# A change to a kernel

A Trainium2 kernel in raw Bass. Each change is traced through the code before it is run; then its result is given, and at the end why.

## The inputs

From the reference program:

~~~python
D_MODEL = 1024
BATCH = 1
SEQ = 512
DEPTH = 1
SSD_EXPAND = 2
SSD_D_INNER = SSD_EXPAND * D_MODEL
SSD_HEAD_DIM = 64
SSD_HEADS = SSD_D_INNER // SSD_HEAD_DIM
SSD_GROUPS = 4
SSD_HEADS_PER_GROUP = SSD_HEADS // SSD_GROUPS
SSD_STATE = 128
SSD_CONV = 4
SSD_CHUNK = 128
SSD_CONV_CH = SSD_D_INNER + 2 * SSD_GROUPS * SSD_STATE
SSD_DT_MIN = 0.001
SSD_DT_MAX = 0.1
DA_HEAD_DIM = 64
DA_HEADS = D_MODEL // (2 * DA_HEAD_DIM)
DA_V_DIM = 2 * DA_HEAD_DIM
DA_WIDTH = DA_HEADS * 2 * DA_HEAD_DIM
Q_BLOCK = 128
N_BRANCH = 2
D_FF = 2816
EPS = 1e-6
IN_SIZES = [SSD_D_INNER, SSD_CONV_CH, SSD_HEADS, DA_WIDTH, DA_WIDTH, DA_WIDTH, N_BRANCH * D_MODEL]
D_IN_PROJ = sum(IN_SIZES)
IN_SPLITS = np.cumsum(IN_SIZES)[:-1].tolist()
GDN_HEADS = 8
GDN_DK = 128
GDN_DV = 128
GDN_CONV = 4
GDN_CHUNK = 64
DSA_HEADS = 8
DSA_KV_HEADS = 2
DSA_DH = 128
IDX_HEADS = 8
IDX_DIM = 64
TOPK_MAX = 256
FFN_CONV = 3
GDN_QK_W = GDN_HEADS * GDN_DK
GDN_V_W = GDN_HEADS * GDN_DV
def setup_inputs(seed=0):
    out = dict(first_inputs(seed))
    for name, value in second_inputs(seed + 1).items():
        if name != "x":
            out[name + "_2"] = value
    return out
def setup_inputs(seed=0):
    import zlib
    import numpy as np
    out = dict(_drawn_inputs(seed))
    spreads = {}
    factors = {'gate_b': 7.844,
     'ssd_conv_b': 3.274,
     'ffn2_post_g': 2.987,
     'norm1_g_2': 5.691,
     'gdn_norm_g_2': 8.0,
     'idx_k_norm_g_2': 8.0,
     'branch_gate_b_2': 8.0,
     'norm2_g_2': 15.345,
     'ffn_conv_b_2': 29.912,
     'final_g_2': 23.83}
    for name, (base, spread) in spreads.items():
        noise = np.random.default_rng([zlib.crc32(name.encode()), seed]).standard_normal(out[name].shape)
        drawn = base * np.exp(spread * noise) if base else spread * noise
        out[name] = __import__('jax').numpy.asarray(drawn.astype(out[name].dtype))
    for name, factor in factors.items():
        out[name] = (out[name] * factor).astype(out[name].dtype)
    return out
~~~

## The kernel

This version passes the check below. Parts that the changes do not touch are left out, as marked.

~~~python
from contextlib import ExitStack
import numpy as np
import concourse.bass as bass
from concourse import mybir
F = mybir.dt.float32
R = mybir.dt.float32r
ALU = mybir.AluOpType
ACT = mybir.ActivationFunctionType
AX = mybir.AxisListType
L = 512
T4 = 4
KB = 8
# ... lines 13 to 28 left out
HALF = (slice(0, 64), slice(64, 128))
# ... lines 30 to 41 left out
    at = 0
# ... lines 43 to 65 left out
    def take(self):
        if not self.left:
            raise RuntimeError("out of " + self.name)
        b, after = self.left.pop(0)
        return Page(b, after, self)
    def take_of(self, bufs):
        i = [any(b is x for x in bufs) for b, _ in self.left].index(True)
        b, after = self.left.pop(i)
# ... lines 74 to 76 left out
        self.b, self.after, self.pool, self.t = b, after, pool, []
    def __getitem__(self, k):
        return self.b[k]
    def release(self, *signals):
        self.pool.left.append((self.b, list(signals)))
# ... lines 82 to 88 left out
    def wait_ge(self, sem, value):
        if self.seen.get(sem.name, 0) < value:
            self.e.wait_ge(sem, value)
            self.seen[sem.name] = value
def costs(s):
    k, w = s["kind"], s.get("i", 0) + 1
    if k == "mm":
        return [("PE", 0.68 * len(s["xs"]), "pe_gemm.mm")]
# ... lines 97 to 101 left out
    if k == "lead":
        return [("PE", 0.36 * sum(len(ks) for i, half, ks in s["units"]), "pe_gemm.mm", 2)]
    if k == "mm_half":
        return [("PE", 0.36 * len(s["xs"]), "pe_gemm.mm")]
    if k == "conv":
        return [("ACT", 0.7), ("DVE", 0.78 * (s["taps"] - 1), "dve_conv.tap", s["taps"] - 1)]
    if k == "keep":
        return [("PE", 0.92 * s["n"])]
    if k == "rstd":
        return [("PE", 0.9 * len(s["src"]), "pe_norm.sum"), ("ACT Ln", 0.7, "act_norm.ln"), ("ACT Exp", 0.63, "act_norm.r")]
    if k == "rstd_split":
        return [("PE", 0.47, "pe_norm.sum"), ("ACT Ln", 0.7, "act_norm.ln"), ("ACT Exp", 0.63, "act_norm.r")]
# ... lines 114 to 117 left out
    if k == "att_front":
        return [("PE", 0.33 * w), ("DVE", 0.4 + 0.27 * w), ("ACT Exp", 0.5 + 0.22 * w, "act_att.P", 1)]
# ... lines 120 to 122 left out
    if k == "pv_turn":
        return [("PE", 0.1 + 0.11 * w, "pe_att.turn"), ("ACT", 0.2 + 0.09 * w, "act_att.A")]
    if k == "pv_mul":
        return [("PE", 0.25 * w, "pe_att.pv"), ("ACT", 0.28, "act_att.o")]
    if k == "ix_score":
        return [("PE", 0.2 * w, "pe_idx.score", 1), ("ACT", 0.4 + 0.22 * w), ("DVE", 0.2 + 0.32 * w, "dve_idx.score", 1)]
# ... lines 129 to 132 left out
    if k == "sp_front":
        return [("PE", 0.14 * w), ("DVE", 0.2 + 0.135 * w), ("ACT Exp", 0.4 + 0.11 * w, "act_spa.P")]
    if k == "sp_soft":
        return [("DVE", 0.25 + 0.09 * (s["f"]["i"] + 1), "dve_spa.P")]
    if k == "gdn_fold" and s["lev"] == 5:
        return [("PE", 1.07), ("DVE", 0.69, "dve_gdn.U")]
    return COSTS.get(k, ())
COSTS = {
    "product": [("PE", 1.44, "pe_gemm.mm")], "act_split": [("ACT", 0.62), ("DVE", 0.69, "dve_ffn.lo")],
# ... lines 142 to 144 left out
    "fast_copy": [("ACT", 0.4, "act_fast.copy")], "fast_silu": [("ACT Silu", 0.4, "act_fast.silu")],
    "fast_add": [("DVE", 0.42, "dve_fast.add")], "fast_mul": [("DVE", 0.69, "dve_fast.prod")],
    "silu_ev": [("ACT Silu", 0.63, "act_ev.out")], "tanh_ev": [("ACT Tanh", 0.63, "act_ev.out")],
    "conv_silu": [("ACT Silu", 0.63, "act_conv.silu")], "silu_z": [("ACT Silu", 0.63, "act_ev.z")],
    "scale": [("DVE", 0.62, "dve_norm.scaled")], "norm_x": [("DVE", 5.4, "dve_norm.x", 7)],
    "norm_u": [("ACT", 0.6), ("DVE", 5.0, "dve_norm.lo", 7)], "lead_all": [("PE", 17.0, "pe_gemm.mm", 2)],
    "half_ev": [("ACT", 0.6, "act_ev.out")], "qkv_ev": [("ACT", 0.6, "act_ev.out")],
    "half_add": [("DVE", 0.69, "dve_ev.add")], "gate_mul": [("DVE", 0.69, "dve_ev.gate")],
    "zg_mul": [("DVE", 0.69, "dve_ev.zg")],
    "sum4": [("DVE", 0.66, "dve_norm.sum4", n) for n in range(3)],
    "gate": [("DVE", 0.69, "dve_ssd.gate", n) for n in range(4)],
    "gate_out": [("DVE", 0.75, "dve_out.x"), ("ACT", 0.62, "act_out.hi")],
    "att_out": [("DVE", 0.75, "dve_out.x"), ("ACT", 0.62, "act_out.hi")],
    "merge1": [("DVE", 1.4, "dve_out.x"), ("ACT", 0.62, "act_out.hi")],
    "merge2": [("DVE", 1.4, "dve_out.x"), ("ACT", 0.62, "act_out.hi")],
    "out_lo": [("DVE", 0.69, "dve_out.lo")],
    "dt": [("DVE", 0.5, "dve_ssd.dt")],
    "soft_a": [("DVE", 0.7), ("ACT Exp", 0.63, "act_soft.e")],
    "soft_b": [("DVE", 0.42), ("DVE", 0.7), ("ACT Ln", 0.63), ("ACT Exp", 0.63, "act_soft.inv")],
    "soft_c": [("DVE", 2.1, "dve_soft.s6")],
    "decay": [("ACT Exp", 0.2), ("DVE", 1.7, "dve_ssd.scan"), ("ACT", 0.62, "act_ssd.achi")],
    "decay_lo": [("DVE", 0.69, "dve_ssd.aclo")],
    "decay_turn": [("PE", 1.6, "pe_ssd.decay"), ("DVE", 0.9, "dve_ssd.alast"), ("ACT Exp", 0.25), ("DVE", 0.3),
                   ("ACT Exp", 0.3, "act_ssd.ddec")],
    "ssd_x": [("PE", 0.44, "pe_ssd.x"), ("DVE", 0.69, "dve_ssd.x")],
    "ssd_cb": [("PE", 0.44), ("PE", 1.2, "pe_ssd.cb"), ("ACT", 2.4, "act_ssd.Y", 3), ("ACT", 0.6, "act_ssd.BN"),
               ("DVE", 0.69, "dve_ssd.CB")],
    "ssd_dec": [("DVE", 0.69, "dve_ssd.dec", n) for n in range(3)],
    "ssd_front": [("PE", 0.23), ("ACT Exp", 1.1, "act_ssd.E")],
    "ssd_mask": [("DVE", 0.75, "dve_ssd.E")],
    "ssd_state": [("PE", 3.2, "pe_ssd.state", 3), ("ACT", 0.6, "act_ssd.state"), ("DVE", 1.4, "dve_ssd.state", 2),
                  ("DVE", 1.4, "dve_ssd.state", 3)],
    "ssd_from": [("PE", 1.3, "pe_ssd.off"), ("ACT Exp", 0.65, "act_ssd.EA"), ("DVE", 0.56, "dve_ssd.EA"), ("DVE", 0.56, "dve_ssd.off")],
    "ssd_y": [("PE", 1.03, "pe_ssd.y"), ("DVE", 0.69, "dve_ssd.y")],
    "turn_v": [("PE", 0.45, "pe_att.turn_v"), ("ACT", 0.6, "act_att.V")],
    "narrow": [("DVE", 0.9), ("ACT Sigmoid", 0.63), ("DVE", 0.45, "dve_gdn.copy")],
    "narrow_scan": [("ACT Exp", 0.2), ("DVE", 2.9, "dve_gdn.nar")],
    "narrow_turn": [("PE", 4.1, "pe_gdn.iw"), ("ACT Exp", 2.2, "act_gdn.cols", 1), ("ACT", 0.6, "act_gdn.iw")],
    "l2": [("DVE", 0.75, "dve_gdn.l2")],
    "gdn_decay": [("PE", 1.0), ("DVE", 0.69, "dve_gdn.seg"), ("DVE", 0.43), ("ACT Exp", 0.65, "act_gdn.gm")],
    "gdn_att": [("PE", 3.1), ("DVE", 2.1, "dve_gdn.AT"), ("DVE", 0.7, "dve_gdn.att")],
    "gdn_turn_k": [("PE", 0.9), ("DVE", 1.4, "dve_gdn.kd", 0), ("DVE", 1.4, "dve_gdn.kd", 1)],
    "gdn_turn_v": [("PE", 0.9), ("DVE", 0.7, "dve_gdn.vb", 0), ("DVE", 0.7, "dve_gdn.vb", 1)],
    "gdn_seed": [("DVE", 1.4, "dve_gdn.U0"), ("DVE", 0.66, "dve_gdn.A", 0), ("DVE", 0.66, "dve_gdn.A", 1)],
    "gdn_seed_turn": [("PE", 1.15), ("ACT", 0.6, "act_gdn.T")],
    "gdn_level": [("PE", 1.07, "pe_gdn.Y"), ("ACT", 0.6, "act_gdn.Y"), ("DVE", 0.5, "dve_gdn.mask")],
# ... lines 191 to 198 stand in the diff
    "ik_mean": [("PE", 0.9), ("DVE", 0.69, "dve_idx.mean")], "ik_norm": [("DVE", 0.75, "dve_idx.ik")],
}
class Dry:
    def __getattr__(self, name):
        return self.op
    def op(self, *a, **k):
        return self
def build(nc, d, out):
    ctx = ExitStack()
    sems = {}
    def sem(name):
        if name not in sems:
            sems[name] = ctx.enter_context(nc.semaphore("s_" + name))
        return sems[name]
    def sb(stack, name, shape, dt=F):
        return stack.enter_context(nc.sbuf_tensor(name, shape, dt))
    par = sb(ctx, "par", [128, NPAR])
    onesc = sb(ctx, "onesc", [128, 4, 128])
    small = sb(ctx, "small", [128, 1024])
    hT = sb(ctx, "hT", [128, KB, L])
    with ExitStack() as ph:
        raw = sb(ph, "raw", [128, 2 * NRAW + 4, 512])
    sb(ctx, "raw_slots", [128, 2 * NRAW, 512])
    sqR = sb(ctx, "sqR", [128, 4, 512], R)
    hl = [sb(ctx, f"hl{i}", [128, 2, KB * 128], R) for i in range(NHL)]
    uR = sb(ctx, "uR", [128, 2, KB, L], R)
    fA = sb(ctx, "fA", [128, NA, L])
    banks = [ctx.enter_context(nc.psum_tensor(f"bank{i}", [128, L], F)) for i in range(8)]
    MB = Pages(banks[:3], "main banks")
    SB = Pages(banks[3:], "side banks")
    low = [fA[:, i, :] for i in range(NA)]
    fp = Pages(low, "fA")
    sp = Pages([], "square pages")
    home = {id(b): (fA, i) for i, b in enumerate(low)}
    act, con, mR, fB = [None] * 3, [None] * 2, [None] * 2, [None] * 2
    sums, plain_act = {}, {}
    def fast_memory(stack, n):
        early = sb(stack, f"act{n}", [128, 2, EARLY, L], R)
        plain_act[n] = sb(stack, f"prod{n}", [128, FB - EARLY, L])
        sums[n] = sb(stack, f"sum{n}", [128, 2, 16, 256], R)
        late = sums[n][:, :, :, :].rearrange("p i (k h) l -> p i k (h l)", h=2)
        to = [(early, k) for k in range(EARLY)] + [(late, k) for k in range(8)] + [(uR, k) for k in range(FB - EARLY - 8)]
        return [(x[:, 0, k, :], x[:, 1, k, :]) for x, k in to]
    with ExitStack() as ph:
        act[0] = fast_memory(ph, 1)
    with ExitStack() as ph:
# ... lines 245 to 269 left out
    gcol, gdl, gbeta, gkd, gkbe, geg = (tok[:, 64 * i:64 * i + 64] for i in range(6))
# ... lines 271 to 290 left out
    def of_pair(x, p):
        return x.rearrange("p (c h) -> p c h", h=8)[:, :, 2 * p:2 * p + 1]
# ... lines 293 to 298 left out
    def tcol(t):
        return slice(t * 128, (t + 1) * 128)
# ... lines 301 to 305 left out
    def sig(name, s, i=0):
        of = name.split(".")[0]
        count[of] = count.get(of, 0) + 1
        if dry[0]:
            place[name, s["id"], i] = count[of]
        assert place[name, s["id"], i] == count[of], (name, s)
        return sem(of), 1
    def on(name, s, i=0):
        of = name.split(".")[0]
        if s is None:
            return sem(of), i
        return sem(of), 1 if dry[0] else place[name, s["id"], i]
# ... lines 318 to 324 left out
    def step(kind, **k):
        s = Step({key: as_now(x) for key, x in k.items()}, kind=kind, id=len(plan))
        plan.append(s)
        spend(s)
        return s
    clock = dict.fromkeys(("PE", "ACT", "DVE", "POOL"), 0.0)
    clock["table"] = ""
    at = {}
# ... lines 333 to 358 left out
    def ready(*xs, banks=0, ahead=AHEAD):
        def now():
            if len(SB.left) < banks:
                return False
            t = max(when(list(xs)), when([y for _, after in SB.left[:banks] for y in after]))
            return t <= clock["PE"] and max(clock["DVE"], clock["ACT"]) <= clock["PE"] + ahead
        while not now():
            yield HOLD
# ... lines 367 to 393 left out
        bs = [x[:, i, :] for i in range(n)]
# ... lines 395 to 425 left out
    def mm(j, bank, xs, first, last, off=0):
# ... lines 427 to 468 left out
    def rstd_split(x, which):
# ... lines 470 to 476 left out
        yield from ready(("dve_norm.sq_lo", s), banks=1)
# ... lines 478 to 484 left out
    def side_rstd(src, which):
# ... lines 486 to 489 left out
        yield from ready(t, banks=1)
# ... lines 491 to 494 left out
    def group_rstd(src, which):
# ... lines 496 to 499 left out
        s2 = step("sum4", qs=qs, s=s)
        qs[1].release(("dve_norm.sum4", s2, 0))
        qs[3].release(("dve_norm.sum4", s2, 1))
        qs[2].release(("dve_norm.sum4", s2, 2))
        yield from ready(("dve_norm.sum4", s2, 2), banks=1)
        r = rstd([(qs[0][:, :], [("dve_norm.sum4", s2, 2)])], which)
# ... lines 506 to 527 left out
        late.update(acc=acc, r=None)
# ... lines 529 to 553 left out
    def mm_half(p, half, js, xs, bank, cut=slice(None)):
# ... lines 555 to 559 left out
        bank.t = [("pe_gemm.mm", s)]
# ... lines 561 to 591 left out
    def boundary_whole(ys, b7, b_sum, gpost, half, gpre, srcs, normed, drop=None, con=None):
# ... lines 593 to 612 left out
        for part in range(2):
            s2 = step("sq_sum", need=("act_norm.sq", s, 5 if part == 0 else 7), qs=qs, part=part, before=s2 if part else None)
            for k in ((1, 3, 5), (7, 2, 6, 4))[part]:
                qs[k].release(("dve_norm.tree", s2, k))
            open_split(js[0] + NHL + part, 2 - part)
        acc = qs[0]
        acc.t = [("dve_norm.tree", s2, 4)]
        bs = [MB.take(), MB.take(), SB.take()]
# ... lines 621 to 684 left out
    def boundary(T, srcs, normed, drop=None, con=None):
        long = len(T["js"]) > 1
        js, bs = [], [MB.take(), MB.take(), SB.take()]
# ... lines 688 to 744 left out
        for part in range(2):
            s2 = step("sq_sum", need=sq_t[7 if part else 5], qs=qs, part=part, before=s2 if part else None)
            for k in ((1, 3, 5), (7, 2, 6, 4))[part]:
                qs[k].release(("dve_norm.tree", s2, k))
            open_split(js[0] + NHL + part, 2 - part)
        acc = qs[0]
        acc.t = [("dve_norm.tree", s2, 4)]
# ... lines 752 to 812 left out
    def normal_sums(gname, n, free):
        x, to = plain_act[n], sums[n]
# ... lines 815 to 817 left out
        def add(i):
            s_sum[i] = step("fast_sum", i=i, x=x, s_x=s_x[KB - 1], s1=s_sum.get(SA1), s2=s_sum.get(SA2),
# ... lines 820 to 831 left out
        at = KB + 2 * (0, 2, 1, 1)[i]
        return x[:, at:at + 2, :].rearrange("p k (h l) -> p (k h) l", h=2)
    def ffn(wg, wu, wd, gpost, gpre, n, free, n0):
        a, st, sR = act[n - 1], plain_act[n], sums[n]
# ... lines 836 to 914 left out
        def product(x, what, i, bank, first=True, need=()):
# ... lines 916 to 920 left out
        def keep_part(b, page, at, minus=True):
            s = step("fast_copy", b=b, bt=list(b.t), page=page, at=at, minus=minus)
            return [("act_fast.copy", s)]
        def add_part(b, page, at, t, minus=True):
# ... lines 925 to 965 left out
        def multiply(j):
            t = scale(W[j], [*W[j].c12, *W[j].c22])
            s = step("fast_mul", p=P[j], w=W[j], need=[P[j].s, *t],
                     to=None if j < EARLY else st[:, j - EARLY, :])
# ... lines 970 to 1026 left out
        def late_act(upto):
            for k in range(max(EARLY, upto), min(upto + 8, FB)):
                s = step("act_split", x=st[:, k - EARLY, :], ready=ta[k] + t_last, to=a[k], after=[])
# ... lines 1030 to 1036 left out
    def conv(b, wname, taps, col, ncol, bias, silu, to=None, half=0):
# ... lines 1038 to 1090 left out
    def schedule(main, sides):
        END = object()
        sides, going, still = list(sides), True, 0
        for x in ("ACT", "DVE", "POOL"):
            clock[x] = max(clock[x], clock["PE"])
        while going or sides:
# ... lines 1097 to 1109 left out
            if not moved:
                clock["PE"] += 0.25
# ... lines 1112 to 1126 left out
        return step(kind, p=p, hi=hi, lo=lo, **k), p, hi, lo
# ... lines 1128 to 1139 left out
    bs = []
# ... lines 1141 to 1181 left out
    def decay_side():
# ... lines 1183 to 1190 left out
        yield from ready(("dve_ssd.scan", s), banks=1)
        b = SB.take()
        s2 = step("decay_turn", dt=dt, ac=ac, b=b, s=s)
        b.release(("dve_ssd.alast", s2))
        dt.release(("pe_ssd.decay", s2))
        ac.release(("pe_ssd.decay", s2), ("dve_ssd.aclo", s3))
        S1["decay"], S1["cum"] = s2, s3
# ... lines 1198 to 1220 left out
    def ssd_core(g):
# ... lines 1222 to 1226 left out
        for t in range(T4):
            yield from ready(*xs, ("act_ssd.ddec", dec), banks=1)
# ... lines 1229 to 1235 left out
        yield from ready(B, C, ("pe_ssd.x", s_x), banks=2)
# ... lines 1237 to 1250 left out
        def front(hh):
            yield from ready(("dve_ssd.aclo", cum), banks=1)
# ... lines 1253 to 1267 left out
        bs = []
        new = None
        yield from ready(BN, ("dve_ssd.dec", s_d, 2), banks=3)
        s_st = step("ssd_state", g=g, BN=BN, xds=xds, bs=bs, prev=prev, s=s_d)
        for t in range(1, T4):
            b = SB.take()
            bs.append(b)
            if t == 1:
                xds[0].release(("pe_ssd.state", s_st, 1))
                new = fp.take()
                new.t = [("act_ssd.state", s_st)]
            else:
                new = xds[t - 1]
                new.t = [("dve_ssd.state", s_st, t)]
            b.release(*new.t)
            prev.append(new)
        BN.release(("pe_ssd.state", s_st, 3))
        yield
        for e2 in range(4):
            yield from ready(prev, C, Y[e2], banks=2)
# ... lines 1288 to 1302 left out
            yield from ready(E[0], E[1], Xd, banks=1)
# ... lines 1304 to 1425 left out
    def softmax_tiles(c, front, soft, V, o):
        P, A = {}, {}
        for n in range(T4 + 1):
            if n < T4:
                P[n] = yield from front(n)
            if n:
                yield from ready(P[n - 1][0], banks=1)
# ... lines 1433 to 1435 left out
            if n:
                yield from ready(A[n - 1], V, banks=1)
# ... lines 1438 to 1442 left out
    def att_head(h):
        Hd = heads[h]
        q, k = Hd["q"], Hd["k"]
        yield from ready(Hd["v"], banks=1)
# ... lines 1447 to 1449 left out
        def front(i):
            yield from ready(q, k, banks=2)
# ... lines 1452 to 1561 left out
    S = [dict() for _ in range(8)]
# ... lines 1563 to 1565 left out
    def narrow_side():
# ... lines 1567 to 1577 left out
        yield from ready(nar, banks=4)
        bs, b, b3 = [SB.take(), SB.take()], SB.take(), SB.take()
# ... lines 1580 to 1613 left out
    def l2(x, scale, to=None, half=0):
# ... lines 1615 to 1623 left out
    def gdn_prep(p, hs):
        H = S[hs[0]]
# ... lines 1626 to 1628 left out
        yield from ready(nar, ("act_gdn.cols", cols, 1), banks=1)
# ... lines 1630 to 1633 left out
        yield from ready(k2, *q, banks=3)
        bb, AT, kk, qk = SB.take(), gp.take(), SB.take(), SB.take()
        s2 = step("gdn_att", p=p, nar=nar, k=k2, q=q, bb=bb, AT=AT, kk=kk, qk=qk, gm=gm, s=s1)
        bb.release(("dve_gdn.beta", s2))
        AT.t = [("dve_gdn.AT", s2)]
        kk.release(*AT.t)
        gm.t = [("dve_gdn.att", s2)]
        qk.release(*gm.t)
        H.update(att=gm)
        yield from ready(k2, banks=2)
        bs, kbe, kd = [SB.take() for _ in range(2)], [gp.take() for _ in range(2)], [fp.take() for _ in range(2)]
        s3 = step("gdn_turn_k", p=p, cols=cols, x=k2, bs=bs, kbe=kbe, kd=kd)
        k2.release(("pe_gdn.k", s3))
        for i in range(2):
            kbe[i].t, kd[i].t = [("dve_gdn.kbe", s3, i)], [("dve_gdn.kd", s3, i)]
            bs[i].release(*kd[i].t)
        H["kd"] = kd
        yield
        yield from ready(v2, banks=2)
        bs, vb = [SB.take() for _ in range(2)], [gp.take() for _ in range(2)]
# ... lines 1654 to 1662 left out
        yield from ready(("dve_gdn.U0", s4), banks=1)
# ... lines 1664 to 1670 left out
        for lev in range(1, 6):
            A = (Ak, Ak2)[(lev + 1) % 2]
            yield from ready(At[(lev + 1) % 2], Tm, banks=1)
            b = SB.take()
            s6 = step("gdn_level", lev=lev, A=A, at=At[(lev + 1) % 2], AT=AT, Tm=Tm, tt=list(Tm.t), Y=Y, free=wY, b=b)
            b.release(("act_gdn.Y", s6))
            if lev < 4:
                At[(lev + 1) % 2] = s_mask = ("dve_gdn.mask", s6)
            yield from ready(("act_gdn.Y", s6), U, banks=2)
            b = SB.take()
            b2 = SB.take() if lev < 5 else None
            s7 = step("gdn_fold", lev=lev, Y=Y, U=U, ut=list(U.t), Tm=Tm, tt=list(Tm.t), s=s6, b=b, b2=b2)
            if lev < 5:
                Tm.t = [("dve_gdn.T", s7)]
                b2.release(*Tm.t)
            U.t = [("dve_gdn.U", s7)]
            b.release(*U.t)
            wY = [("pe_gdn.fold", s7)]
            yield
        Tm.release(("pe_gdn.Y", s6))
        Y.release(*wY)
        Ak.release(("pe_gdn.Y", s6))
        Ak2.release(("pe_gdn.Y", s6))
        AT.release(s_mask)
        yield from ready(U, *vb, banks=2)
        bs, u = [SB.take() for _ in range(2)], [fp.take() for _ in range(2)]
        s8 = step("gdn_u", U=U, vb=vb, bs=bs, u=u)
        for i in range(2):
            u[i].t = [("act_gdn.u", s8, i)]
            bs[i].release(*u[i].t)
            vb[i].release(("pe_gdn.u", s8, i))
        yield
        yield from ready(U, *kbe, banks=2)
        bs, w = [SB.take() for _ in range(2)], [fp.take() for _ in range(2)]
        s9 = step("gdn_w", U=U, kbe=kbe, bs=bs, w=w)
        for i in range(2):
            w[i].t = [("act_gdn.w", s9, i)]
            bs[i].release(*w[i].t)
            kbe[i].release(("pe_gdn.w", s9))
        U.release(("pe_gdn.w", s9))
        H.update(u=u, w=w)
        S[hs[1]]["w"] = w
        yield
    def gdn_scan(p, hs):
        H = S[hs[0]]
        q, w, u, kd, att = [S[h]["q"] for h in hs], H["w"], H["u"], H["kd"], H["att"]
        st_, vn = fp.take(), fp.take()
        o = [fp.take() for _ in range(2)]
        before = None
# ... lines 1720 to 1733 stand in the diff
            bo.release(("dve_gdn.o", s2))
            before = s2
            yield
        for x in (st_, vn, att, *q, *w, *u, *kd):
            x.release(("pe_gdn.o", s2))
        o[0].t = o[1].t = [("dve_gdn.o", s2)]
        H["o"] = o
    def gdn_out(p, hs):
        o = S[hs[0]]["o"]
        yield from ready(*o)
        qs = [fp.take() for _ in range(2)]
        s = step("gdn_norm", p=p, o=o, qs=qs)
        for q in qs:
            q.release(("dve_gdn.sum", s))
        yield from until(lambda: zg[hs[1]] is not None)
        z = [zg[h] for h in hs]
        yield from ready(("dve_gdn.on", s), *z, banks=2)
        bs = [SB.take() for _ in range(2)]
        s2 = step("gdn_out", o=o, bs=bs, z=z, zt=[*z[0].t, *z[1].t], s=s)
        for i in range(2):
            o[i].release(("pe_gdn.out", s2, i))
            z[i].t = [("dve_gdn.out", s2)]
            bs[i].release(*z[i].t)
        yield
    def plain(j):
        if id(W2[j]) in ahead:
            return ahead.pop(id(W2[j]))
        yield from room(ROOM2)
        b = yield from ugemm(W2[j])
        return evict("qkv_ev", b, scale=None)
    def project_idx():
        x = yield from plain(49)
        ikp[0] = x
        yield
        for i in range(4):
            iq[i] = yield from plain(45 + i)
            yield
    def project_kv():
        for i in range(2):
            dk[i] = yield from plain(41 + i)
            yield
        for i in range(2):
            s = yield from plain(43 + i)
            dv_[i] = turn_v(1, s)
            yield
    def indexer(i):
# ... lines 1780 to 1783 left out
        for h2 in range(4):
            yield from ready(x, iq[h2], banks=2, ahead=BEHIND)
            bs, rl = [], []
            s = step("ix_score", i=i, h2=h2, W=W, iq=iq[h2], ik=x, cols=S2["cols"], bs=bs, rl=rl, sc=sc, before=list(sc.t))
# ... lines 1788 to 1811 left out
    def sparse_head(h):
        q, k, V = dq[h], dk[h // 4], dv_[h // 4]
        o = fp.take()
        def front(i):
            yield from ready(q, k, *([masks[i]] if i else []), banks=1)
# ... lines 1817 to 1860 left out
    def index_side():
        yield from until(lambda: iq[3] is not None and "cols" in S2)
        x = ikp[0]
        yield from ready(x, banks=1)
# ... lines 1865 to 1926 left out
    late.update(acc=qs[0], r=None)
# ... lines 1928 to 1954 left out
    ys_, bs, t_sum, t_r = [MB.take(), MB.take()], [SB.take(), SB.take()], [], []
# ... lines 1956 to 1977 left out
        go = Once(e)
# ... lines 1979 to 1998 left out
    def tensor_program(e):
        go = Once(e)
        def after(*signals):
            for x in signals:
                go.wait_ge(*on(*x))
# ... lines 2004 to 2112 left out
        def decay_turn(s):
# ... lines 2114 to 2117 left out
            for q in range(T4):
                e.transpose(s.b[:, q * 32:q * 32 + 32], ac[0:32, tcol(q)], one)
            for q in range(T4):
                e.transpose(s.b[:, 128 + q * 32:160 + q * 32], dt[0:32, tcol(q)], one)
# ... lines 2122 to 2125 left out
        def ssd_x(s):
# ... lines 2127 to 2130 left out
            for i in range(4):
                t = e.transpose(s.b[:, tcol(i)], s.xs[i][:, tcol(s.i)], con[0][:, 0:128])
            t.then_inc(*sig("pe_ssd.x", s))
        def ssd_cb(s):
            after(*s.B.t, *s.b.after)
            for t in range(T4):
                i = e.transpose(s.b[:, tcol(t)], s.B[:, tcol(t)], con[0][:, 0:128])
            i.then_inc(*sig("pe_ssd.B", s))
            after(*s.C.t, *s.b2.after)
            for t in range(T4):
                i = e.matmul(s.b2[:, tcol(t)], s.B[:, tcol(t)], s.C[:, tcol(t)], start=True, stop=True)
            i.then_inc(*sig("pe_ssd.cb", s))
        def ssd_state(s):
            after(*s.BN.t)
            for t in range(1, T4):
                go.wait_ge(*on("dve_ssd.dec", s.s, t - 1))
                after(*s.bs[t - 1].after)
                e.matmul(s.bs[t - 1][:, :], s.BN[:, tcol(t - 1)], s.xds[t - 1][:, :], start=True,
                         stop=True).then_inc(*sig("pe_ssd.state", s, t))
# ... lines 2150 to 2155 left out
        def ssd_from(s):
# ... lines 2157 to 2160 left out
            for t in range(1, T4):
                after(*s.prev[t - 1].t)
                i = e.matmul(s.b2[:, tcol(t)], s.prev[t - 1][:, tcol(s.i)], s.C[:, tcol(t)], start=True, stop=True)
            i.then_inc(*sig("pe_ssd.off", s))
        def ssd_y(s):
            after(*s.E[0].t, *s.E[1].t, *s.yb.after)
            for t in range(T4):
                after(*s.Xd[t].t)
                for i in range(2):
                    at = (2 * s.e2 + i) * 64
                    x = e.matmul(s.yb[64 * i:64 * i + 64, tcol(t)], s.Xd[t][:, at:at + 64], s.E[i][:, tcol(t)], start=True, stop=True)
            x.then_inc(*sig("pe_ssd.y", s))
        def turn_v(s):
            go.wait_ge(*on(*con_in[s.c]))
            after(*s.src.t, *s.b.after)
            for t in range(T4):
                i = e.transpose(s.b[:, tcol(t)], s.src[:, tcol(t)], con[s.c][:, 0:128])
            i.then_inc(*sig("pe_att.turn_v", s))
        def pv_turn(s):
            after(*s.P.t, *s.b.after)
            for k in range(s.i + 1):
                i = e.transpose(s.b[:, tcol(k)], s.P[:, tcol(k)], con[s.c][:, 0:128])
            i.then_inc(*sig("pe_att.turn", s))
        def pv_mul(s):
            after(*s.A.t, *s.V.t, *s.b.after)
            for k in range(s.i + 1):
                i = e.matmul(s.b[:, 0:128], s.V[:, tcol(k)], s.A[:, tcol(k)], start=k == 0, stop=k == s.i)
            i.then_inc(*sig("pe_att.pv", s))
        def att_front(s):
            after(*s.q.t, *s.k.t)
            for m in range(2):
                after(*s.bs[m].after)
                rows = slice(64 * m, 64 * m + 64)
                e.matmul(s.bs[m][:, 0:128 * (s.i + 1)], s.q[rows, tcol(s.i)], s.k[rows, 0:128 * (s.i + 1)], start=True,
                         stop=True).then_inc(*sig("pe_att.S", s, m))
        def narrow_turn(s):
            after(*s.nar.t, *s.bs[0].after, *s.bs[1].after)
            go.wait_ge(*on(*con_in[1]))
            for c in range(C8):
                x, at = s.nar[:, c * 64:c * 64 + 64], c % 4 * 128
                for i in range(2):
                    t = e.matmul(s.bs[c // 4][HALF[i], at:at + 104], x, con[1][:, i:i + 104], start=True, stop=True)
# ... lines 2203 to 2209 left out
            for t in range(T4):
                i = e.transpose(s.b3[:, tcol(t)], s.nar[:, tcol(t)], con[1][:, 0:128])
            i.then_inc(*sig("pe_gdn.iw", s))
        def gdn_decay(s):
            after(*s.nar.t, *s.b.after)
            for i, r in enumerate(HALF):
# ... lines 2216 to 2218 left out
        def gdn_att(s):
            after(*s.bb.after)
            for i, r in enumerate(HALF):
# ... lines 2222 to 2225 left out
            for c in range(C8):
                at = slice(c * 64, c * 64 + 64)
                for i, r in enumerate(HALF):
# ... lines 2229 to 2232 left out
            for c in range(C8):
                at = slice(c * 64, c * 64 + 64)
                for i, r in enumerate(HALF):
# ... lines 2236 to 2238 left out
        def turn_pair(s, name):
            after(*s.x.t)
            for c in range(C8):
                if c % 4 == 0:
                    after(*s.bs[c // 4].after)
                i = e.transpose(s.bs[c // 4][:, tcol(c % 4)], s.x[:, tcol(c)], con[1][:, 0:128])
# ... lines 2245 to 2249 left out
        def blocks64(b, x, y):
            for c in range(C8):
                at = slice(c * 64, c * 64 + 64)
                for r in HALF:
                    i = e.matmul(b[r, at], x[r, at], y[r, at], start=True, stop=True)
            return i
        def gdn_seed_turn(s):
            go.wait_ge(*on("dve_gdn.U0", s.s))
            after(*s.b.after)
            for c in range(C8):
                at = slice(c * 64, c * 64 + 64)
                for r in HALF:
                    i = e.matmul(s.b[r, at], s.U[r, at], con[1][r, r], start=True, stop=True)
            i.then_inc(*sig("pe_gdn.seed", s))
        def gdn_level(s):
            after(s.at, *s.tt, *s.b.after)
            blocks64(s.b, s.A, s.Tm).then_inc(*sig("pe_gdn.Y", s))
        def gdn_fold(s):
            go.wait_ge(*on("act_gdn.Y", s.s))
            after(*s.ut)
            if s.lev < 5:
                after(*s.b2.after)
                blocks64(s.b2, s.U, s.Y).then_inc(*sig("pe_gdn.foldT", s))
            after(*s.b.after)
            blocks64(s.b, s.Y, s.U).then_inc(*sig("pe_gdn.fold", s))
        def gdn_u(s):
            after(*s.U.t)
            for n in range(2):
                after(*s.vb[n].t, *s.bs[n].after)
                for c in range(4):
                    at = slice(256 * n + c * 64, 256 * n + c * 64 + 64)
                    for r in HALF:
                        i = e.matmul(s.bs[n][r, tcol(c)], s.U[r, at], s.vb[n][r, tcol(c)], start=True, stop=True)
                i.then_inc(*sig("pe_gdn.u", s, n))
        def gdn_w(s):
            after(*s.U.t, *s.kbe[0].t, *s.kbe[1].t, *s.bs[0].after, *s.bs[1].after)
            for c in range(C8):
                at = slice(c * 64, c * 64 + 64)
                for i, r in enumerate(HALF):
                    t = e.matmul(s.bs[i][:, at], s.kbe[c // 4][r, tcol(c % 4)], s.U[r, at], start=True, stop=True)
            t.then_inc(*sig("pe_gdn.w", s))
        def scan_v(s):
            if not s.c:
                return
            after(*s.b.after)
            go.wait_ge(*on("dve_gdn.state", s.before, 1))
            for i in range(2):
# ... lines 2297 to 2302 stand in the diff
                go.wait_ge(*on("dve_gdn.vn", s.s))
            else:
                after(*s.u[0].t)
            v = (s.vn if c else s.u[0])[:, 0:128]
            if c < C8 - 1:
                after(*s.bs[0].after, *s.bs[1].after, *s.kd[c // 4].t)
# ... lines 2309 to 2320 stand in the diff
            for n in range(2):
                after(*s.bs[n].after)
                for c in range(4):
                    i = e.transpose(s.bs[n][:, tcol(c)], s.o[n][:, tcol(c)], con[1][:, 0:128])
                i.then_inc(*sig("pe_gdn.out", s, n))
        def ik_mean(s):
            after(*s.xt, *s.b.after)
            e.matmul(s.b[:, :], onesc[:, O128, :], s.x[:, :], start=True, stop=True).then_inc(*sig("pe_idx.mean", s))
        def ix_score(s):
            after(*s.iq.t, *s.ik.t)
            for m in range(2):
                rows = slice(64 * m, 64 * m + 64)
                after(*s.bs[m].after)
                e.matmul(s.bs[m][:, 0:s.W], s.iq[rows, tcol(s.i)], s.ik[rows, 0:s.W], start=True,
                         stop=True).then_inc(*sig("pe_idx.score", s, m))
        def sp_front(s):
            after(*s.q.t, *s.k.t, *s.b.after)
            W = 128 * (s.i + 1)
            e.matmul(s.b[:, 0:W], s.q[:, tcol(s.i)], s.k[:, 0:W], start=True, stop=True).then_inc(*sig("pe_spa.S", s))
        do = {"mm": mm, "product": product, "lead": lead, "lead_all": lead_all, "sum_first": sum_first, "keep": keep, "mm_half": mm_half, "end_first": end_first, "end_sum": end_sum, "rstd": rstd, "rstd_split": rstd_split, "decay_turn": decay_turn, "ssd_x": ssd_x, "ssd_cb": ssd_cb,
              "ssd_state": ssd_state, "ssd_front": ssd_front, "ssd_from": ssd_from, "ssd_y": ssd_y, "turn_v": turn_v,
              "pv_turn": pv_turn, "pv_mul": pv_mul, "att_front": att_front, "narrow_turn": narrow_turn,
              "gdn_decay": gdn_decay, "gdn_att": gdn_att, "gdn_turn_k": gdn_turn_k, "gdn_turn_v": gdn_turn_v,
              "gdn_seed_turn": gdn_seed_turn, "gdn_level": gdn_level, "gdn_fold": gdn_fold, "gdn_u": gdn_u, "gdn_w": gdn_w,
              "scan_v": scan_v, "scan_s": scan_s,
              "gdn_out": gdn_out, "ik_mean": ik_mean, "ix_score": ix_score, "sp_front": sp_front}
        for s in plan:
            if s.kind in do:
                do[s.kind](s)
    def scalar_program(e):
        go = Once(e)
        table = [None]
        def after(*signals):
            for x in signals:
                go.wait_ge(*on(*x))
        def activate(o, i, func, **k):
            sets = TABLES.get(func.name)
            if sets and table[0] not in sets:
                e.preload_act_table_set(sets[0])
                table[0] = sets[0]
            return e.activation(o, i, func, **k)
        def init(s):
            for k in range(KB):
                e.dma_start(hT[:, k, :], d["xT"][k * 128:(k + 1) * 128, :]).then_inc(sem(f"x{k}_in"), 16)
        def con_load(s):
            after(*s.after)
# ... lines 2367 to 2503 left out
        def soft_b(s):
# ... lines 2505 to 2507 left out
            go.wait_ge(*on("dve_soft.s2", s))
# ... lines 2509 to 2528 left out
        def ssd_state(s):
            go.wait_ge(*on("pe_ssd.state", s, 1))
            after(*s.prev[0].after)
            e.copy(s.prev[0][:, :], s.bs[0][:, :]).then_inc(*sig("act_ssd.state", s))
        def ssd_front(s):
# ... lines 2534 to 2536 left out
            for t in range(T4):
                i = activate(s.E[:, tcol(t)], s.b[:, tcol(t)], ACT.Exp, bias=nacN[:, 32 * t + s.H:32 * t + s.H + 1])
# ... lines 2539 to 2575 left out
        def pv_mul(s):
            go.wait_ge(*on("pe_att.pv", s))
            after(*s.o.after)
            e.copy(s.o[:, tcol(s.i)], s.b[:, 0:128]).then_inc(*sig("act_att.o", s))
# ... lines 2580 to 2592 left out
        def narrow_turn(s):
            go.wait_ge(*on("pe_gdn.cols", s))
            for n in range(2):
# ... lines 2596 to 2599 left out
                activate(geg[:, at].rearrange("p (c h) -> p c h", h=8), x[:, :, 0:8], ACT.Exp).then_inc(*sig("act_gdn.eg", s, n))
# ... lines 2601 to 2660 left out
    def vector_program(e):
        go = Once(e)
        def after(*signals):
            for x in signals:
                go.wait_ge(*on(*x))
# ... lines 2666 to 2773 left out
        def sq_sum(s):
            for i, j in (((0, 1), (2, 3), (4, 5)), ((6, 7), (0, 2), (4, 6), (0, 4)))[s.part]:
                go.wait_ge(*on(*s.need))
                if j == 2:
                    go.wait_ge(*on("dve_norm.tree", s.before, 5))
# ... lines 2779 to 2813 left out
        def fast_sum(s):
# ... lines 2815 to 2820 left out
            if s.i == SA4:
                go.wait_ge(*on("dve_fast.sum", s.s2))
# ... lines 2823 to 2882 left out
        def soft_b(s):
# ... lines 2884 to 2888 left out
            e.scalar_tensor_tensor(out=s.e1[r, :], in0=s.w[r, :], scalar=-1.0, in1=s.e1[r, :], op0=ALU.add,
                                   op1=ALU.subtract).then_inc(*sig("dve_soft.s2", s))
        def soft_c(s):
            r = s.rows
            go.wait_ge(*on("dve_soft.s2", s.b))
# ... lines 2894 to 2940 left out
        def ssd_state(s):
            for t in range(2, T4):
                new, old = s.prev[t - 1], s.prev[t - 2]
                after(*old.t)
                go.wait_ge(*on("pe_ssd.state", s, t))
# ... lines 2946 to 2948 left out
                e.tensor_tensor(new[:, :], new[:, :], s.bs[t - 1][:, :], ALU.add).then_inc(*sig("dve_ssd.state", s, t))
# ... lines 2950 to 3064 left out
        def narrow_turn(s):
            go.wait_ge(*on("act_gdn.beta2", s, 1))
            go.wait_ge(*on("act_gdn.eg", s, 1))
            e.tensor_tensor(gkbe, gbeta, geg, ALU.mult).then_inc(*sig("dve_gdn.kbecol", s))
        def col(x, p):
            return of_pair(x, p).broadcast_to([128, C8, 64])
        def col4(x, p, n):
            return of_pair(x, p)[:, 4 * n:4 * n + 4, :].broadcast_to([128, 4, 128])
# ... lines 3073 to 3088 left out
        def gdn_att(s):
# ... lines 3090 to 3100 left out
            e.tensor_tensor(s.gm[:, :], s.gm[:, :], s.qk[:, :], ALU.mult).then_inc(*sig("dve_gdn.att", s))
        def gdn_turn_k(s):
            go.wait_ge(*on("dve_gdn.kbecol", s.cols))
            go.wait_ge(*on("act_gdn.cols", s.cols, 1))
            go.wait_ge(*on("pe_gdn.k", s))
            for n in range(2):
                after(*s.kbe[n].after, *s.kd[n].after)
                e.tensor_tensor(v3(s.kbe[n]), v3(s.bs[n]), col4(gkbe, s.p, n), ALU.mult).then_inc(*sig("dve_gdn.kbe", s, n))
                e.tensor_tensor(v3(s.kd[n]), v3(s.bs[n]), col4(gkd, s.p, n), ALU.mult).then_inc(*sig("dve_gdn.kd", s, n))
        def gdn_turn_v(s):
            go.wait_ge(*on("act_gdn.cols", s.cols, 1))
            go.wait_ge(*on("pe_gdn.v", s))
            for n in range(2):
                after(*s.vb[n].after)
                e.tensor_tensor(v3(s.vb[n]), v3(s.bs[n]), col4(gbeta, s.p, n), ALU.mult).then_inc(*sig("dve_gdn.vb", s, n))
        def gdn_seed(s):
            lv = CCOLS["level"][0]
            after(*s.AT.t, *s.U.after)
            e.tensor_tensor(v8(s.U), v8(s.AT), chunks8(con[1][:, lv:lv + 64]), ALU.mult).then_inc(*sig("dve_gdn.Um", s))
            go.wait_ge(*on("dve_gdn.Um", s))
            e.tensor_tensor(v8(s.U), chunks8(cc(1, "id64")), v8(s.U), ALU.subtract).then_inc(*sig("dve_gdn.U0", s))
            for n in range(2):
                after(*s.A[n].after)
                e.tensor_tensor(v8(s.A[n]), v8(s.AT), chunks8(con[1][:, lv + 64 * (n + 1):lv + 64 * (n + 2)]),
                                ALU.mult).then_inc(*sig("dve_gdn.A", s, n))
        def gdn_level(s):
            if s.lev < 4:
                at = CCOLS["level"][0] + 64 * (s.lev + 2)
                go.wait_ge(*on("pe_gdn.Y", s))
                e.tensor_tensor(v8(s.A), v8(s.AT), chunks8(con[1][:, at:at + 64]), ALU.mult).then_inc(*sig("dve_gdn.mask", s))
        def gdn_fold(s):
            if s.lev < 5:
                go.wait_ge(*on("pe_gdn.foldT", s))
                after(*s.tt)
                e.tensor_tensor(s.Tm[:, :], s.Tm[:, :], s.b2[:, :], ALU.subtract).then_inc(*sig("dve_gdn.T", s))
            go.wait_ge(*on("pe_gdn.fold", s))
            after(*s.ut)
            e.tensor_tensor(s.U[:, :], s.U[:, :], s.b[:, :], ALU.subtract).then_inc(*sig("dve_gdn.U", s))
        def scan_v(s):
            if not s.c:
                return
            after(*s.vn.after)
            go.wait_ge(*on("pe_gdn.wS", s))
            go.wait_ge(*on("pe_gdn.o", s.before))
            after(*s.u[s.c // 4].t)
            e.tensor_tensor(s.vn[:, 0:128], s.u[s.c // 4][:, tcol(s.c % 4)], s.b[:, 0:128],
                            ALU.subtract).then_inc(*sig("dve_gdn.vn", s))
        def scan_s(s):
# ... lines 3149 to 3155 stand in the diff
                for i in range(2):
                    if c:
                        go.wait_ge(*on("dve_gdn.state", s.before, i))
                        d = gdl[:, 8 * c + 2 * s.p + i:8 * c + 2 * s.p + i + 1]
                        x = e.scalar_tensor_tensor(out=s.st[:, tcol(i)], in0=s.st[:, tcol(i)], scalar=d, in1=s.bs[i][:, 0:128],
                                                   op0=ALU.mult, op1=ALU.add)
                    else:
                        x = e.tensor_copy(s.st[:, tcol(i)], s.bs[i][:, 0:128])
                    x.then_inc(*sig("dve_gdn.state", s, i))
            go.wait_ge(*on("pe_gdn.o", s))
# ... lines 3166 to 3177 stand in the diff
            for n in range(2):
                go.wait_ge(*on("act_gdn.sq", s, n))
                x = e.reduce_sum(rs[:, 4 * n:4 * n + 4], v3(s.qs[n]), AX.X)
            x.then_inc(*sig("dve_gdn.sum", s))
            go.wait_ge(*on("act_gdn.rs", s))
            for n in range(2):
                x = e.tensor_tensor(v3(s.o[n]), v3(s.o[n]), over(rs[:, 4 * n:4 * n + 4][:, :, None], 128), ALU.mult)
            x.then_inc(*sig("dve_gdn.on", s))
        def gdn_out(s):
            after(*s.zt)
            for n in range(2):
                go.wait_ge(*on("pe_gdn.out", s, n))
                x = s.bs[n][:, :].rearrange("p (c i l) -> p c i l", i=2, l=64)
                for i in range(2):
                    z = s.z[i][:, 256 * n:256 * n + 256].rearrange("p (c l) -> p c l", l=64)
                    t = e.scalar_tensor_tensor(out=z, in0=x[:, :, i, :], scalar=pc("gnorm"), in1=z, op0=ALU.mult, op1=ALU.mult)
            t.then_inc(*sig("dve_gdn.out", s))
        def ik_mean(s):
            go.wait_ge(*on("pe_idx.mean", s))
            e.tensor_tensor(s.x[:, :], s.x[:, :], s.b[:, :], ALU.subtract).then_inc(*sig("dve_idx.mean", s))
        def ik_norm(s):
            after(*s.r.t, *s.x.t)
            e.scalar_tensor_tensor(out=s.x[:, :], in0=s.x[:, :], scalar=pc("ikg"), in1=s.r[:, :], op0=ALU.mult,
                                   op1=ALU.mult).then_inc(*sig("dve_idx.ik", s))
        def ix_score(s):
            W, sc = s.W, s.sc
            go.wait_ge(*on("act_gdn.iw", s.cols))
            for m in range(2):
                w = iwN[:, 32 * s.i + 2 * s.h2 + m:32 * s.i + 2 * s.h2 + m + 1]
                if s.h2 or m:
                    go.wait_ge(*on("act_idx.relu", s, m))
                    after(*([("dve_idx.score", s, 0)] if m else s.before))
                    x = e.scalar_tensor_tensor(out=sc[:, 0:W], in0=s.rl[m][:, 0:W], scalar=w, in1=sc[:, 0:W], op0=ALU.mult,
                                               op1=ALU.add)
                else:
                    go.wait_ge(*on("pe_idx.score", s, 0))
                    after(*sc.after)
                    x = e.tensor_scalar(sc[:, 0:W], s.bs[0][:, 0:W], 0.0, w, ALU.max, ALU.mult)
                x.then_inc(*sig("dve_idx.score", s, m))
        def ix_top(s):
            W, sc, wk = s.W, s.sc, s.wk
            top = m8[:, 8 * (s.i - 1):8 * s.i]
            if s.n == 0:
                after(*sc.t)
                go.wait_ge(*on(*con_in[1]))
# ... lines 3223 to 3287 left out
        do = {"setup": setup, "ids": ids, "act_split": act_split, "fast_scale": fast_scale, "fast_sum": fast_sum, "fast_lo": fast_lo,
# ... lines 3289 to 3298 left out
              "scan_v": scan_v, "scan_s": scan_s, "gdn_norm": gdn_norm, "gdn_out": gdn_out, "ik_mean": ik_mean,
# ... lines 3300 to 3305 left out
        go = Once(e)
        def after(*signals):
            for x in signals:
                go.wait_ge(*on(*x))
# ... lines 3310 to 3361 left out
        at, n = CCOLS[name]
# ... lines 3363 to 3379 left out
        at = CCOLS["level"][0] + 64 * lev
# ... lines 3381 to 3385 left out
        at, n = PCOLS[name]
# ... lines 3387 to 3424 left out
    at = [0, 3072, 4096, 4104, 4112, 5136, 5392, 5648, 6160, 6224, 6232, 7256, 8280]
# ... lines 3426 to 3441 left out
~~~

## The check

Each version is built for the chip and then run in the instruction-level simulator with its race detector on. The run must end, and the outputs must be finite and agree with the reference within bounds. A version can fail by a data race, a semaphore race, a deadlock, NaN or inf, wrong values, a read of memory that it has not written, or a refusal by the build. The simulator fills memory that was never written with NaN and refuses most reads of bytes that still belong to an earlier tile.

## Change 1, to the kernel above

~~~diff
--- before.py
+++ after.py
@@ -191,8 +191,8 @@
     "gdn_fold": [("PE", 2.14, "pe_gdn.fold"), ("DVE", 0.69, "dve_gdn.T"), ("DVE", 0.69, "dve_gdn.U")],
     "gdn_u": [("PE", 1.95), ("ACT", 0.6, "act_gdn.u", 0), ("ACT", 0.6, "act_gdn.u", 1)],
     "gdn_w": [("PE", 1.93), ("ACT", 0.6, "act_gdn.w", 0), ("ACT", 0.6, "act_gdn.w", 1)],
-    "scan_v": [("PE", 0.4), ("DVE", 0.3, "dve_gdn.vn")],
-    "scan_s": [("PE", 1.1, "pe_gdn.o"), ("DVE", 0.35, "dve_gdn.state", 0), ("DVE", 0.35, "dve_gdn.state", 1),
+    "scan_v": [("PE", 0.7), ("DVE", 0.3, "dve_gdn.vn")],
+    "scan_s": [("PE", 0.75, "pe_gdn.o"), ("DVE", 0.35, "dve_gdn.state", 0), ("DVE", 0.35, "dve_gdn.state", 1),
                ("DVE", 0.6, "dve_gdn.o")],
     "gdn_norm": [("ACT", 1.25), ("DVE", 1.0, "dve_gdn.sum"), ("ACT Ln", 0.45), ("DVE", 1.4, "dve_gdn.on")],
     "gdn_out": [("PE", 1.6), ("DVE", 1.9, "dve_gdn.out")],
@@ -1720,14 +1720,11 @@
         for c in range(C8):
             if c:
                 yield from ready(("dve_gdn.state", before, 1), ("dve_gdn.state", before, 0), *w, banks=1)
-            b = SB.take() if c else None
-            s = step("scan_v", c=c, w=w, u=u, b=b, st=st_, vn=vn, before=before)
-            if c:
-                b.release(("dve_gdn.vn", s))
-            yield from ready(("dve_gdn.vn", s), *u, *kd, banks=3)
+            bo = SB.take()
+            s = step("scan_v", c=c, w=w, u=u, q=q, b=bo, st=st_, vn=vn, before=before)
+            yield from ready(("dve_gdn.vn", s), *u, *kd, banks=2)
             bs = [SB.take() for _ in range(2)] if c < C8 - 1 else []
-            bo = SB.take()
-            s2 = step("scan_s", c=c, p=p, q=q, kd=kd, att=att, bs=bs, bo=bo, st=st_, vn=vn, u=u, o=o, s=s, before=before,
+            s2 = step("scan_s", c=c, p=p, kd=kd, att=att, bs=bs, bo=bo, st=st_, vn=vn, u=u, o=o, s=s, before=before,
                       cols=S2["cols"])
             for i, x in enumerate(bs):
                 x.release(("dve_gdn.state", s2, i))
@@ -2297,6 +2294,10 @@
                 after(*s.w[i].t)
                 t = e.matmul(s.b[HALF[i], 0:128], s.w[i][:, s.c * 64:s.c * 64 + 64], s.st[:, tcol(i)], start=True, stop=True)
             t.then_inc(*sig("pe_gdn.wS", s))
+            after(*s.q[0].t, *s.q[1].t)
+            for i in range(2):
+                t = e.matmul(s.b[HALF[i], 128:256], s.q[i][:, s.c * 64:s.c * 64 + 64], s.st[:, tcol(i)], start=True, stop=True)
+            t.then_inc(*sig("pe_gdn.qS", s))
         def scan_s(s):
             c, at, to = s.c, slice(s.c * 64, s.c * 64 + 64), tcol(s.c % 4)
             if c:
@@ -2309,12 +2310,9 @@
                 for i, r in enumerate(HALF):
                     t = e.matmul(s.bs[i][:, 0:128], s.kd[c // 4][r, to], v[r, :], start=True, stop=True)
                 t.then_inc(*sig("pe_gdn.kv", s))
-            after(*s.bo.after, *s.att.t, *s.q[0].t, *s.q[1].t)
-            if c:
-                for i in range(2):
-                    e.matmul(s.bo[HALF[i], 0:128], s.q[i][:, at], s.st[:, tcol(i)], start=True, stop=True)
+            after(*s.bo.after, *s.att.t)
             for r in HALF:
-                t = e.matmul(s.bo[r, 128:256], s.att[r, at], v[r, :], start=True, stop=True)
+                t = e.matmul(s.bo[r, 256:384], s.att[r, at], v[r, :], start=True, stop=True)
             t.then_inc(*sig("pe_gdn.o", s))
         def gdn_out(s):
             go.wait_ge(*on("dve_gdn.on", s.s))
@@ -3149,7 +3147,8 @@
             c, to = s.c, tcol(s.c % 4)
             if c < C8 - 1:
                 go.wait_ge(*on("pe_gdn.kv", s))
-                go.wait_ge(*on("pe_gdn.o", s))
+                if c:
+                    go.wait_ge(*on("pe_gdn.qS", s.s))
                 go.wait_ge(*on("act_gdn.dl", s.cols))
                 if c == 0:
                     after(*s.st.after)
@@ -3166,12 +3165,12 @@
             if c % 4 == 0:
                 after(*s.o[c // 4].after)
             if c:
-                e.tensor_copy(s.o[c // 4][:, to], s.bo[:, 128:256]).then_inc(*sig("dve_gdn.o2", s))
+                e.tensor_copy(s.o[c // 4][:, to], s.bo[:, 256:384]).then_inc(*sig("dve_gdn.o2", s))
                 go.wait_ge(*on("dve_gdn.o2", s))
-                x = e.scalar_tensor_tensor(out=s.o[c // 4][:, to], in0=s.bo[:, 0:128], scalar=of_pair(geg, s.p)[:, c, :],
+                x = e.scalar_tensor_tensor(out=s.o[c // 4][:, to], in0=s.bo[:, 128:256], scalar=of_pair(geg, s.p)[:, c, :],
                                            in1=s.o[c // 4][:, to], op0=ALU.mult, op1=ALU.add)
             else:
-                x = e.tensor_copy(s.o[0][:, to], s.bo[:, 128:256])
+                x = e.tensor_copy(s.o[0][:, to], s.bo[:, 256:384])
             x.then_inc(*sig("dve_gdn.o", s))
         def gdn_norm(s):
             rs = ors[:, 0:8]
~~~

### Trace

1. The diff, in order.
- `COSTS`: the planner estimates change, `scan_v` PE 0.4 to 0.7 and `scan_s` PE 1.1 to 0.75.
- `gdn_scan`: one side bank `bo` per chunk replaces `b` and `bo`. It is taken before `scan_v`, also for c = 0, and is passed as `b=bo`. `q` moves to `scan_v`. The second `ready` asks for 2 banks instead of 3.
- PE `scan_v`: two matmuls into `s.b[HALF[i], 128:256]` and a new signal `pe_gdn.qS`.
- PE `scan_s`: the q matmuls leave, and the att product goes to columns 256:384.
- DVE `scan_s`: the state update waits `pe_gdn.qS` of `s.s` in place of `pe_gdn.o`. The reads move to 256:384 and 128:256.

2. Columns and bytes. A bank is `[128, L]` fp32 with L = 512, so 2 KiB per partition. wS fills 0:128, qS 128:256 and att 256:384. The last byte is 384*4 = 1536, inside the bank. The three column ranges are disjoint.

3. Do the starts erase one another? Every matmul here has `start=True, stop=True`. The Trainium skill's PSUM page says that a first matmul clears the written bits of the bank and quadrants but not the data. No partial sum is continued, so the wS and qS values survive the later starts. Output rows `HALF[i]` cover 64 partitions each, as before.

4. Chunk c = 0. `scan_v` returns at `if not s.c: return` on both PE and DVE. PE `scan_s` then does `after(*s.bo.after, *s.att.t)` and writes 256:384. DVE copies `s.bo[:, 256:384]` into `s.o[0]` after `pe_gdn.o`. Columns 0:256 are neither written nor read in that trip. `pe_gdn.qS` is waited for only under `if c:`, so no missing key is looked up in `place`.

5. Chunk c = 1, PE. `after(*s.b.after)`, then the wait on `dve_gdn.state` of `before`, index 1. Then w times st into 0:128, signalled by `t.then_inc(*sig("pe_gdn.wS", s))`. Call that value n on semaphore `pe_gdn`. Next `after(*s.q[0].t, *s.q[1].t)`, two matmuls into 128:256, and `pe_gdn.qS` as value n+1. Each is an SBUF operand pair with a PSUM output, legal on PE. Nothing between n and n+1 waits for DVE.

6. Chunk c = 1, DVE `scan_v`. Its waits are `s.vn.after`, `go.wait_ge(*on("pe_gdn.wS", s))` with value n, `pe_gdn.o` of `before` (a value below n) and `s.u[...]`. It then reads `s.b[:, 0:128]`. Before the change, `s.b` was a bank that held only wS, and the q product went into the separate `bo`. Now `s.b` is `bo`. Can the DVE read run while PE writes 128:256 of the same bank?

7. What orders them? On the PE side, the qS matmuls wait for q's signals only. Those belong to q's preparation, not to this `vn`, and from c = 2 on they are already satisfied because c = 1 waited for them. On the DVE side, n is enough and n+1 is never asked for. `Once` could only hide the gap if DVE had already seen n+1. The programs walk the plan in order, and this step creates n+1, so that has not happened. The pair is unordered in both directions.

8. Is disjoint column use enough? The Trainium skill's PSUM page says no: a TensorE write and a VectorE read on one bank and one 32-partition quadrant at the same time raise a collision, also for disjoint columns. The DVE read spans all 128 partitions. The qS matmul for i = 0 writes partitions 0 to 63 and i = 1 writes 64 to 127, so all quadrants are shared. The qS matmuls are next in the PE queue when wS completes, just when DVE is released. The overlap is the likely schedule, not a rare one.

9. Chunk c = 4, a middle trip: the same pair, with `s.u[1][:, tcol(0)]` as the other DVE input. Chunk c = 7: `bs` is empty, and `scan_v` is unchanged, so the pair recurs. It arises in 7 chunks per pair of heads.

10. The att matmuls share the bank too. PE `scan_s` for c > 0 waits `dve_gdn.vn`, which is the completion of the DVE read of 0:128. The DVE reads of 128:256 and 256:384 wait for `pe_gdn.o`. Those two uses are ordered.

11. The dropped `pe_gdn.o` before the state write. It protected `st` against the q matmuls. They now precede `pe_gdn.qS`, which DVE waits for on c = 1 to 6. The wS matmuls read `st` earlier, and PE matmuls complete in program order. `vn` is rewritten only after `pe_gdn.o` of `before`. No read of `st` is left open.

12. Releases. `q` is released on `pe_gdn.o` of the last chunk, after its qS matmuls. `bo` is released on `dve_gdn.o`, the last read. The old `b.release` goes with its `take`, so no bank is returned twice.

13. Bank supply. `SB` holds 5 banks. At c = 0, `bo = SB.take()` has no `ready(banks=1)` before it, and `bo` is now held across the `ready(..., banks=2)` yields. Exhaustion would need several other holders at that moment. With one scan in progress, 4 banks remain. The lines that start the sides are left out, so neither a raise in `take` nor a stalled planner can be claimed.

14. Weighing. The arithmetic, the `st` ordering and the bank layout hold. The open place is the DVE subtract on `s.b[:, 0:128]`, gated by `pe_gdn.wS`, beside PE's qS writes to the same bank. The neighbouring code gives concurrent readers and writers separate banks, as with `bs[0]` and `bs[1]` in `ssd_state`, and this change drops that separation. It would be met at chunk 1 of the first pair. The planner risk of step 13 would come sooner but is only possible. The forecast is a PSUM bank conflict, reported as a data race. The remaining doubt is whether the detector counts disjoint columns of one bank.

Verdict before the run: it fails with a data race (chance of passing: 20 in 100).

### Result

The version failed with a data race.

~~~text
PsumBankConflict: PSUM bank conflict (core 0): DVE READ(bank6) and the earlier PE WRITE(bank6) both use PSUM bank 6, partitions 0-31, and nothing orders them: the earlier instruction is PE instruction #9059 and engine DVE is only synchronized with PE instructions through #9058.
Prior Instruction I-11292 :  PE Matmult out=[dt.float32@bank6_set+128:[[512, 64], [1, 128]]] in=[dt.float32@fB2_set+2048:[[13824, 128], [1, 128]], dt.float32@fA_set+4672:[[5632, 128], [1, 64]]] start_tensor_calc=True stop_tensor_calc=True tile_size=(128, 64) tile_position=(0, 0) 
Current Instruction I-23656 : DVE TensorTensor wait:S[s_act_gdn]>=18 out=[dt.float32@fA_set+5120:[[5632, 128], [1, 128]]] in=[dt.float32@fA_set+2688:[[5632, 128], [1, 128]], dt.float32@bank6_set:[[512, 128], [1, 128]]] op=AluOpType.subtract  update:S[s_dve_gdn]++1
~~~

## Trying a fix

Steps 6 to 8: in bank 6, DVE's subtract I-23656 is synchronized with PE only through #9058 (`pe_gdn.wS`), while #9059, I-11292, is the qS matmul on partitions 0-63. The subtract must wait for `pe_gdn.qS`, the last write; this keeps the shared bank and the early q product.

~~~diff
--- before.py
+++ after.py
@@ -3139,5 +3139,5 @@
                 return
             after(*s.vn.after)
-            go.wait_ge(*on("pe_gdn.wS", s))
+            go.wait_ge(*on("pe_gdn.qS", s))
             go.wait_ge(*on("pe_gdn.o", s.before))
             after(*s.u[s.c // 4].t)
~~~

`pe_gdn.qS` follows both qS matmuls, and PE's next write to that bank waits for `dve_gdn.vn`, so the subtract is ordered on both sides. Plan, counts and bank supply stay as they were. PE waits for `q`, whose signals come from earlier steps, so no cycle is visible. A second fault that the first hid, around `st` or the dropped `pe_gdn.o` wait, is possible, but the printed orderings cover both. Chance of passing: 92 in 100.

The patched version passed the check.

The run bears out that one wait orders the subtract after both qS matmuls; nothing was run on a chip. This cures the fault and keeps the change's shared bank and early q product. It gives up the overlap of the `vn` subtract with qS. "the last write" is false: the att product writes 256:384 of that bank later, behind `dve_gdn.vn`. That `q`'s signals come from earlier steps rests on left-out lines.

## Why change 1 failed

The rule comes from the Trainium skill's PSUM page and the check: two engines on one bank and quadrant need an order between them, even at disjoint columns. Before the change, wS stood alone in `b`, and the q matmuls went to `bo` in `scan_s`, after the `dve_gdn.vn` wait. On a chip the accesses would do harm if they overlap: the page records status 1004 and mostly wrong reader data.

The trace in hindsight. Steps 6 to 8 decided it. The addresses agree with chunk 1, as step 14 forecast: 4672 is 9*512 + 64, so c*64 = 64, and 2688 is 5*512 + 128, which is `tcol(1)`.

Step 5's "Nothing between n and n+1 waits for DVE" and step 7's reading of q's signals rest on left-out lines that fill `q.t`. The message bears out that no such wait orders this pair.

The doubt whether disjoint columns count is settled: they do. Step 13's unchecked `SB.take()` at c = 0, and `bo` held across a yield, stand in the patched version too, which built and passed.

To carry over. When matmul outputs with separate completion signals are packed into one PSUM bank, check that a reader released by the first signal is ordered with the later writes to the same bank and quadrants. Disjoint columns do not order or separate them.
